# A change to a kernel

A Trainium2 kernel in Tile. Each change is traced through the code before it is run; then its result is given, and at the end why.

## The inputs

From the reference program:

~~~python
D_MODEL = 2048
BATCH = 1
SEQ = 256
DEPTH = 2
N_MIXERS = 2
N_MLA_LAYERS = (DEPTH + 1) // 2
N_SSM_LAYERS = DEPTH // 2
D_FF = 4 * D_MODEL
RMS_EPS = 1e-6
MLA_HEADS = 16
QK_NOPE_DIM = 128
QK_ROPE_DIM = 64
QK_HEAD_DIM = QK_NOPE_DIM + QK_ROPE_DIM
V_HEAD_DIM = 128
Q_LORA_RANK = 512
KV_LORA_RANK = 512
MLA_IN_DIM = Q_LORA_RANK + KV_LORA_RANK + QK_ROPE_DIM
ROPE_THETA = 10000.0
Q_BLOCK = 128
SSM_EXPAND = 2
SSM_D_INNER = SSM_EXPAND * D_MODEL
SSM_HEAD_DIM = 64
SSM_HEADS = SSM_D_INNER // SSM_HEAD_DIM
SSM_GROUPS = 8
SSM_HEADS_PER_GROUP = SSM_HEADS // SSM_GROUPS
SSM_STATE = 128
SSM_CONV_WIDTH = 4
SSM_CHUNK = 256
SSM_CONV_DIM = SSM_D_INNER + 2 * SSM_GROUPS * SSM_STATE
SSM_IN_DIM = SSM_D_INNER + SSM_CONV_DIM + SSM_HEADS
kernel_name = "hybrid_mla_mamba2_sqrelu_trunk"
~~~

The reference program's inputs, by name, type and shape:

~~~text
x: float32 [1, 256, 2048]
positions: int32 [1, 256]
mix_norm_g: float32 [2, 2048]
mlp_norm_g: float32 [2, 2048]
mlp_w_in: float32 [2, 2048, 8192]
mlp_w_out: float32 [2, 8192, 2048]
mla_w_in: float32 [1, 2048, 1088]
mla_q_norm_g: float32 [1, 512]
mla_w_uq: float32 [1, 512, 3072]
mla_kv_norm_g: float32 [1, 512]
mla_w_ukv: float32 [1, 512, 4096]
mla_qk_norm_q: float32 [1, 192]
mla_qk_norm_k: float32 [1, 192]
mla_w_o: float32 [1, 2048, 2048]
ssm_w_in: float32 [1, 2048, 10304]
ssm_conv_w: float32 [1, 4, 6144]
ssm_conv_b: float32 [1, 6144]
ssm_dt_bias: float32 [1, 64]
ssm_a_log: float32 [1, 64]
ssm_d: float32 [1, 64]
ssm_norm_g: float32 [1, 4096]
ssm_w_out: float32 [1, 4096, 2048]
~~~

## The kernel

This version passes the check below. Parts that the changes do not touch are left out, as marked.

~~~python
import math
from contextlib import ExitStack
import numpy as np
import concourse.bacc as bacc
import concourse.bass as bass
import concourse.tile as tile
from concourse import bass_utils, mybir
F32 = mybir.dt.float32
F32R = mybir.dt.float32r
I32 = mybir.dt.int32
AF = mybir.ActivationFunctionType
ALU = mybir.AluOpType
AX = mybir.AxisListType
PSUM = bass.MemoryType.PSUM
P = 128
S = 256
D = 2048
FF = 8192
EPS = 1e-6
HEADS = 16
UNITS = 8
HD = 192
GROUPS = 8
SCALE = HD ** -0.5
NEG = -1.0e30
# ... lines 26 to 32 stand in the diff
    rest, parts = 1 / (2 * pi), []
    for _ in range(5):
        e = math.floor(math.log2(float(rest)))
        step = Fraction(2) ** (e - 11)
        part = (rest / step).__floor__() * step
        parts.append(float(part))
        rest -= part
    return parts
class Unit:
    def __init__(self, key, nk, n, loads, make):
        self.key, self.nk, self.n, self.loads, self.make = key, nk, n, loads, make
class Load:
    def __init__(self, pool, src):
        self.pool, self.src, self.tile = pool, src, None
class Flow:
    def __init__(self, nc, pools, seq, ahead):
        self.nc, self.pools, self.ahead = nc, pools, ahead
        self.units = [u for entry in seq for u in entry(self)]
        self.loaded, self.done, self.at = 0, 0, 0
# ... lines 52 to 64 left out
    def halves(self, raw, n, step=None):
        nc = self.nc
        h = self.pools["wh"].tile([P, 1024], F32R, tag="wh", name=f"wh{self.done}")
        lo = self.pools["wl"].tile([P, 1024], F32R, tag="wl", name=f"wl{self.done}")
# ... lines 69 to 89 left out
    def next(self, key):
        j, u = self.at, self.units[self.at]
        assert u.key == key, (u.key, key)
        self.load(j + 1 + self.ahead[0])
        self.convert(j + 1 + self.ahead[1])
        self.at += 1
        return u, self.split.pop(j)
# ... lines 97 to 107 left out
def classical(key, src, nk=4, n=512):
# ... lines 109 to 119 left out
def part(key, src):
    def units(flow):
        ld = Load("raw", src)
        return [Unit(key, 2, 512, [ld], lambda: flow.halves(ld.tile, 1024))]
    return units
# ... lines 125 to 131 left out
        add = lambda out, a, b: nc.vector.tensor_tensor(st[out].tile, st[a].tile, st[b].tile, ALU.add)
# ... lines 133 to 157 left out
class Trunk:
# ... lines 159 to 170 left out
        self.queue, self.pump = [], None
# ... lines 172 to 176 left out
    def banks(self, ctx, *sizes):
        pools = [ctx.enter_context(self.tc.tile_pool(name=name, bufs=n, space=PSUM, reuse_waits="tile"))
                 for name, n in zip(("acc", "sm", "yp"), sizes)]
        self.acc, self.sm, self.yp = pools * 3 if len(pools) == 1 else pools
    def ps(self, pool, name):
        return pool.tile([P, 512], F32, tag=pool.name, name=self.name(name))
    def later(self, n, fn):
        self.queue.append([n, fn])
    def tick(self):
        ready = []
        for e in self.queue:
            e[0] -= 1
        ready = [e for e in self.queue if e[0] < 0]
        self.queue = [e for e in self.queue if e[0] >= 0]
        for e in ready:
            e[1]()
        if self.pump:
            self.pump()
# ... lines 195 to 197 left out
    def stat(self, n):
        return self.st.tile([P, 16], F32, tag="st", name=self.name("st"))[:, :n]
    def scratch(self):
        return self.s2.tile([P, 512], F32, tag="s2", name=self.name("s2"))
    def acc_tile(self):
        return self.ps(self.acc, "acc")
    def bank(self, wide=True):
        if wide == "acc":
            return self.acc_tile()
        self.nsm += 1
        if wide and self.nsm % 2:
            return self.ps(self.yp, "yp")
        return self.ps(self.sm, "sm")
    def ktile(self, pool, dt=F32R):
        return pool.tile([P, 4, 256], dt, tag=pool.name, name=self.name(pool.name))
    def rsqrt(self, ssq, n, width, eps=EPS, scale=None):
        nc = self.nc
        r = self.stat(n)
        if width:
            ssq, v = self.stat(n), ssq
            nc.gpsimd.tensor_scalar(ssq, v, 1.0 / width, eps, ALU.mult, ALU.add)
        nc.gpsimd.tensor_tensor(r, ssq, self.mhalf[:, :n], ALU.pow)
        return r
    def square_sum(self, src, acc, scale=1.0):
        n = src.shape[-1]
        junk = self.scratch()
        self.nc.scalar.activation(junk[:, :n], src, AF.Square, scale=scale, accum_out=acc)
    def split_out(self, h, lo, src):
        self.nc.scalar.activation(h, src, AF.Copy)
        self.nc.vector.tensor_tensor(lo, src, h.bitcast(F32), ALU.subtract)
    def transposes(self, src, h, lo, t, wide=True):
        sl = slice(t * P, (t + 1) * P)
        self.transposed(src, h[:, :, sl], lo[:, :, sl], wide)
    def transposed(self, src, h, lo, wide=True):
# ... lines 232 to 235 left out
    def block(self, keys, lhs, n=512, accs=None, first=True, last=True, mid=()):
        nc = self.nc
        if accs is None:
            accs = [self.acc_tile() for _ in range(2)]
        kt = 0
        for ik, key in enumerate(keys):
            for nk, wh, wl, end in self.flow.piece(key):
                en = last and ik == len(keys) - 1 and end
                for q in range(nk):
                    for t in range(2):
                        ah, al = lhs(kt + q, t)
                        nc.tensor.matmul(accs[t][:, :n], ah, wh[:, q, :], start=first and kt + q == 0, stop=False)
                        nc.tensor.matmul(accs[t][:, :n], al, wh[:, q, :], start=False, stop=False)
                for q in range(nk):
                    for t in range(2):
                        nc.tensor.matmul(accs[t][:, :n], lhs(kt + q, t)[0], wl[:, q, :], start=False, stop=en and q == nk - 1)
                kt += nk
                if not end:
                    for fn in mid:
# ... lines 255 to 260 stand in the diff
        acc = self.bank(False)
        for kt in range(16):
            for i in range(2):
                nc.tensor.matmul(acc[:, :256], w[kt // 8][:, kt % 8], tiles[kt // 4][i][:, kt % 4],
                                 start=kt == 0 and i == 0, stop=kt == 15 and i == 1)
        s = self.scratch()
        nc.vector.tensor_copy(s[:, :256], acc[:, :256])
        def fold():
            b = self.bank(False)
            for t in range(2):
                nc.tensor.matmul(b[:, t * 64:(t + 1) * 64], s[:, t * P:(t + 1) * P], self.cst[:, C_SEL:C_SEL + 64],
                                 start=True, stop=True)
            then(b)
        self.later(lag, fold)
        self.tick()
    def from_tiles(self, tiles, off=0):
        def lhs(kt, t):
            h, lo = tiles[(kt + off) // 4]
            sl = slice(t * P, (t + 1) * P)
            return h[:, (kt + off) % 4, sl], lo[:, (kt + off) % 4, sl]
        return lhs
    def boundary_begin(self, gain, by_tile=False):
        self.nx = {} if by_tile else [None] * 4
        self.by_tile = by_tile
        self.nx_ssq = self.stat(8)
        self.nx_gain = gain
    def gain_tile(self, src):
        t = self.gb.tile([P, 512], F32, tag="gb", name=self.name("gb"))
        self.nc.sync.dma_start(t, src)
        return t
    def finalize(self, nb, accs, wide=True):
        nc = self.nc
        g = self.gain_tile(self.nx_gain[nb])
        if not self.by_tile:
            self.nx[nb] = (self.ktile(self.xtp), self.ktile(self.xtp))
        elif nb % 2 == 0:
            for t in range(2):
                self.nx[nb // 2, t] = [self.ktile(self.xtp).rearrange("p a b -> p (a b)").rearrange("p (k n) -> p k n", n=P)
                                       for _ in range(2)]
        for t in range(2):
            if self.by_tile:
                h, lo = (v[:, 4 * (nb % 2):4 * (nb % 2) + 4] for v in self.nx[nb // 2, t])
            else:
                h, lo = (v[:, :, t * P:(t + 1) * P] for v in self.nx[nb])
            x = self.x[t][nb]
            nc.vector.tensor_tensor(x, accs[t], x, ALU.add)
            xg = self.scratch()
            nc.vector.tensor_tensor(xg, x, g, ALU.mult)
            self.square_sum(x, self.nx_ssq[:, t * 4 + nb:t * 4 + nb + 1])
            self.later(0, lambda h=h, lo=lo, xg=xg: self.transposed(xg, h, lo, wide))
    def boundary_end(self):
        self.xT = self.nx
        self.set_rstd(self.nx_ssq)
# ... lines 314 to 317 left out
        keep = self.rs_pool[self.phase % 2]
# ... lines 319 to 321 left out
        self.rs = [keep[:, t:t + 1] for t in range(2)]
        self.rsh = [keep[:, 2 + t:3 + t] for t in range(2)]
    def add_residual(self, nb, accs):
        for t in range(2):
            x = self.x[t][nb]
            self.nc.vector.tensor_tensor(x, accs[t], x, ALU.add)
    def start(self, seq):
        nc, d = self.nc, self.d
        self.flow = Flow(nc, self.wp, seq, (6, 3))
        cst = self.c.tile([P, C_END], F32, name="cst")
        self.cst = cst
        self.ident = cst[:, C_ID:C_ID + P]
# ... lines 334 to 336 left out
        bank = self.ps(self.sm, "warmed")
        for _ in range(WARM):
# ... lines 339 to 353 left out
        self.rs_pool = [self.c.tile([P, 4], F32, name=f"rs{i}") for i in range(2)]
        self.phase = 0
        self.xT = [(self.ktile(self.xtp), self.ktile(self.xtp)) for _ in range(4)]
# ... lines 357 to 375 left out
        ssq = self.stat(8)
# ... lines 377 to 384 left out
        for n, at in enumerate(X_AT):
            self.later(at, lambda n=n: stats(n))
    def mlp(self, layer, gain):
        with ExitStack() as ctx:
            self.banks(ctx, 4, 2, 2)
            mp = ctx.enter_context(self.tc.tile_pool(name="mlp", bufs=1, reuse_waits="tile"))
            for name, n in (("rx", 4), ("ry", 1)):
                self.flow.pools[name] = ctx.enter_context(self.tc.tile_pool(name=name, bufs=n, reuse_waits="tile"))
# ... lines 393 to 396 left out
        f, S = {}, {}
# ... lines 398 to 425 left out
    def mlp_body(self, mp, layer, gain):
        nc = self.nc
        xa, rs = self.xT, self.rs
        us = {}
        def hidden(r, pp, j, t):
# ... lines 431 to 433 left out
            h, lo = us[pp, j]
# ... lines 435 to 439 left out
        def lhs_x(kt, t):
            return [v[:, kt % 8] for v in xa[kt // 8, t]]
        def lhs_u(pp):
            return self.from_tiles([us[pp, 0], us[pp, 1]])
        S, steps = self.combinations(mp, xa)
        S["M1"], S["N4"], S["M2"] = xa[0, 0], xa[1, 1], xa[1, 0]
        out, bank, v, count = {}, {}, {}, {}
        due = []
        at = [0.0, 0.0]
        def when(us, fn):
            due.append((at[0] + us, fn))
        def move(us):
            at[0] += us
            for e in [e for e in due if e[0] <= at[0]]:
                due.remove(e)
                e[1]()
        def turn(r, p, j, t, us):
            fn = hidden(r, p, j, t)
            at[1] = max(at[0] + us, at[1] + TR_GAP)
# ... lines 459 to 474 stand in the diff
            nc.scalar.activation(r, r, AF.Relu, scale=rs[t])
            return r
        def after(name, p):
            if name == "M1":
                v["m1"] = self.scratch()
                nc.scalar.activation(v["m1"], bank["M1"], AF.Copy)
            elif name in ("N5", "N6"):
# ... lines 482 to 484 left out
                w, c, e = (self.scratch() for _ in range(3))
                sub(w, bank["N6"], v["m1"])
                plus(c, bank["N5"], w)
                plus(w, bank["N7"], w)
                plus(e, bank["N7"], c)
# ... lines 490 to 494 left out
            elif name == "M2":
                plus(v["m1"], bank["M2"], v["m1"])
                turn(relu_in_place(v["m1"], 0), p, 0, 0, TR[2])
            elif name == "N3":
                plus(v["c"], bank["N3"], v["c"])
                turn(relu_in_place(v["c"], 0), p, 1, 0, TR[3])
        tokens = plan()
        inside = False
        when(5, steps[0])
        when(10, steps[1])
        for tok in tokens:
            key = (tok[0], layer) + tok[1:]
            if tok[0] == "s":
                _, p, name, d = tok
                if not inside:
                    inside = True
                    self.flow.ahead = (6, 3)
                if count.setdefault(name, 0) % 4 == 0:
# ... lines 513 to 519 stand in the diff
                move(1.36)
            elif tok[0] == "c":
# ... lines 522 to 528 stand in the diff
                    if j:
                        when(3, steps[2])
                if o % 2:
                    self.tick()
                move(2.72)
            else:
# ... lines 535 to 541 stand in the diff
        move(1e9)
        assert not self.queue
        if gain is not None:
            self.boundary_begin(gain)
        for nb in range(4):
            keys = [("mo", layer, 7, nb, q) for q in range(2)]
            if gain is None and nb == 3:
                self.last_block(keys, lhs_u(7))
                break
            accs = self.block(keys, lhs_u(7))
            if gain is not None:
                self.finalize(nb, accs)
            else:
                for t in range(2):
                    self.result(t, nb, slice(0, 512), accs[t])
        if gain is not None:
# ... lines 558 to 562 left out
    def last_block(self, keys, lhs):
        units = [(wh, wl) for key in keys for nk, wh, wl, end in self.flow.piece(key)]
        for t, cols in ((0, slice(0, 512)), (1, slice(0, 256)), (1, slice(256, 512))):
            acc = self.acc_tile()
            for i, (wh, wl) in enumerate(units):
                for q in range(2):
                    ah, al = lhs(2 * i + q, t)
# ... lines 570 to 642 left out
        ssq = self.stat(2)
# ... lines 644 to 655 left out
    def mla(self, gain):
        nc, d = self.nc, self.d
        with ExitStack() as ctx:
            mp = ctx.enter_context(self.tc.tile_pool(name="mla", bufs=1, reuse_waits="tile"))
            self.mla_body(mp, gain)
    def mla_body(self, mp, gain):
# ... lines 662 to 665 left out
        def setup():
            nc.gpsimd.memset(mask[:, P:256], 0.0)
            for o in (0, 256):
                nc.scalar.activation(mask[:, o:o + P], self.cst[:, C_MQ:C_MQ + P], AF.Copy)
            self.rope_tables(mp)
        self.later(2, setup)
        xT = self.from_tiles(self.xT)
        accs = self.block([("ain", "c", q) for q in range(4)], xT)
        for fn in self.latent(accs, d["kvg"], ckv):
            self.later(3, fn)
        accs = self.block([("ain", "q", q) for q in range(4)], xT)
# ... lines 677 to 692 left out
        U = [dict() for _ in range(UNITS)]
# ... lines 694 to 808 left out
        lhs = self.from_tiles(oT)
        wo = lambda nb, qs: [("wo", q, nb) for q in qs]
        def wob(nb, q, accs=None):
# ... lines 812 to 852 left out
        self.finalize(0, a0)
        wob(1, 3, a1)
        self.finalize(1, a1)
        for nb in (2, 3):
            self.finalize(nb, self.block(wo(nb, range(4)), lhs))
        self.boundary_end()
    def ssm(self, gain):
        with ExitStack() as ctx:
            self.banks(ctx, 4, 2, 2)
            sp = ctx.enter_context(self.tc.tile_pool(name="ssm", bufs=1, reuse_waits="tile"))
            dp = ctx.enter_context(self.tc.tile_pool(name="cum", bufs=1, space=bass.MemoryType.DRAM))
# ... lines 864 to 934 stand in the diff
            nc.vector.tensor_tensor(z, s, s, ALU.mult)
            nc.vector.tensor_scalar(q, z, 1.0 / 17, None, ALU.mult)
            for c in (15, 13, 11, 9, 7, 5, 3):
                nc.vector.scalar_tensor_tensor(q, q, 1.0 / c, z, ALU.add, ALU.mult)
# ... lines 939 to 1109 stand in the diff
TR = (10, 8, 7, 7, 5)
TR_GAP = 4
PAUSE = 2.7
def merged(p, blocks):
    main = [(n, d) for d in range(4) for n in ("M1", "N7", "N5", "N6") if n != "N5" or d not in LATE5]
    late = [(n, d) for d in range(4) for n in ("N5", "N4") if n == "N4" or d in LATE5]
# ... lines 1116 to 1120 left out
    t = work = 0.0
    rest, done, out = -9.0, {}, []
    def ready(n, d):
        if n in ("N4", "N5"):
            return t >= done.get(("N6", d), 1e9) + 12 or (n, d) in main
# ... lines 1126 to 1130 left out
    while main or late or second or units:
        op = next((q for q in (late, main, second) if q and ready(*q[0])), None)
        filler = t >= rest and len(units) > (4 if p == 7 and op else 0)
        if filler and (op is None or work > t * ve / pe - 2):
            b, o = units.pop(0)
            out.append(b + (o,))
            t, work = t + 2.72, work + 1.22
            if not units or units[0][0] != b:
                rest, work = t + (PAUSE if b[0] == "o" else 10), work + 1.37
        else:
# ... lines 1141 to 1144 left out
            t, work = t + 1.36, work + (1.22 if n == "N5" and d in LATE5 else vector.get(n, 2.44))
# ... lines 1146 to 1151 left out
def plan():
    out = [("c", 0, 0, o) for o in range(8)]
    for p in range(1, 8):
        first = [(("o", p - 2, 3), 4)] if p > 1 else [(("c", 0, 1), 8)]
        out += merged(p, first + [(("o", p - 1, nb), 4) for nb in range(4 if p == 7 else 3)])
    return out
def sequence(d):
    seq = []
    add = lambda *a: seq.append(classical(*a))
# ... lines 1161 to 1176 left out
    def mlp(i):
        mi, mo = d[f"mi{i}"], d[f"mo{i}"]
        unit = [seven(i, p, mi) for p in range(8)]
        for tok in plan():
            if tok[0] == "s":
                seq.append(lambda flow, t=tok: [unit[t[1]](flow, *t[2:])])
            else:
                kind, p, j, o = tok
                src = mi[o // 2, 2 * p + j] if kind == "c" else mo[2 * p + o // 2, j]
                seq.append(part((kind, i) + tok[1:], src[:, (o % 2) * 1024:(o % 2) * 1024 + 1024]))
        for nb in range(4):
            for q in range(2):
# ... lines 1189 to 1211 stand in the diff
    with ExitStack() as ctx:
        ctx.enter_context(tc.manual_schedule(engines={mybir.EngineType.PE}))
        k = Trunk(tc, ctx, d, out)
        with ExitStack() as front:
            k.banks(front, 8)
            k.start(sequence(d))
# ... lines 1218 to 1222 left out
def pieces(w, n=512):
    K, N = w.shape
    return np.ascontiguousarray(w.reshape(K // 512, 4, P, N // n, n).transpose(0, 3, 2, 1, 4)).reshape(K // 512, N // n, P, 4 * n)
def narrow(w):
    return np.ascontiguousarray(w.reshape(16, P, 64).transpose(1, 0, 2)).reshape(P, 1024)
def rows(v, n):
    return np.ascontiguousarray(np.broadcast_to(v.reshape(-1, 1, n), (v.size // n, P, n)))
def kernel(x, positions, mix_norm_g, mlp_norm_g, mlp_w_in, mlp_w_out,
# ... lines 1231 to 1238 left out
    a["xT"] = np.ascontiguousarray(x.T.reshape(4, 4, P, S).transpose(0, 2, 1, 3))
    a["pos"] = np.ascontiguousarray(f(positions).reshape(2, P).T)
# ... lines 1241 to 1244 left out
    kv = f(mla_w_ukv)[0].reshape(512, UNITS, 2, 2, P).transpose(0, 1, 3, 2, 4).reshape(512, 4096)
# ... lines 1246 to 1248 left out
        a[f"mi{i}"] = pieces(f(mlp_w_in)[i])
        a[f"mo{i}"] = pieces(f(mlp_w_out)[i])
    a["si"] = pieces(wi[:, :10240])
    a["sidt"] = narrow(wi[:, 10240:])
    a["so"] = pieces(f(ssm_w_out)[0])
    a["g"] = np.stack([rows(f(mlp_norm_g)[0], 512), rows(f(mix_norm_g)[1], 512), rows(f(mlp_norm_g)[1], 512)])
# ... lines 1255 to 1261 stand in the diff
    inv = (10000.0 ** (-np.arange(0, 64, 2, dtype=np.float64) / 64)).astype(np.float32)
    rep = lambda v: np.broadcast_to(f(v).reshape(1, -1), (P, f(v).size))
    cw = f(ssm_conv_w)[0].reshape(4, 48, P).transpose(2, 1, 0).reshape(P, 192)
# ... lines 1265 to 1271 stand in the diff
    out = nc.dram_tensor("out", (S, D), F32, kind="ExternalOutput").ap()
    with tile.TileContext(nc) as tc:
        trunk(tc, d, out)
    res = bass_utils.run_bass_kernel_spmd(nc, [a], core_ids=[0])
    return res.results[0]["out"].reshape(1, S, D)
~~~

## The check

Each version is built for the chip and then run in the instruction-level simulator with its race detector on. The run must end, and the outputs must be finite and agree with the reference within bounds. A version can fail by a data race, a semaphore race, a deadlock, NaN or inf, wrong values, a read of memory that it has not written, or a refusal by the build. The simulator fills memory that was never written with NaN and refuses most reads of bytes that still belong to an earlier tile. Tile gives a tile its slot at its first write; tiles of one tag take their slots in the order in which the code first writes them, while other ready work may be reordered; a deadlock over slots is found when the kernel is built.

## Change 1, to the kernel above

~~~diff
--- before.py
+++ after.py
@@ -26,7 +26,7 @@
 LEAST = -3.0e38
 MAGIC = 12582912.0
 C_ID, C_G0, C_GQ, C_GK, C_MQ, C_TRI, C_SEL = 0, 128, 144, 336, 528, 656, 784
-C_INV, C_DTB, C_ALOG, C_CW, C_CB, C_END = 848, 880, 944, 1008, 1200, 1248
+C_INV, C_DTB, C_ALOG, C_CW, C_CB, C_DSK, C_END = 848, 880, 944, 1008, 1200, 1248, 1312
 def inv_two_pi_parts():
     from fractions import Fraction
     pi = Fraction(3141592653589793238462643383279502884197169399375105820974944592307816406286, 10 ** 75)
@@ -255,6 +255,17 @@
                         fn()
             self.tick()
         return accs
+    def products(self, accs, key, lhs, kt, first, last):
+        nc = self.nc
+        u, (h, lo) = self.flow.next(key)
+        for q in range(2):
+            k = 2 * kt + q
+            wh, wl = h[:, q * 512:(q + 1) * 512], lo[:, q * 512:(q + 1) * 512]
+            for t, b in enumerate(accs):
+                ah, al = lhs(k, t)
+                nc.tensor.matmul(b, ah, wh, start=first and q == 0, stop=False)
+                nc.tensor.matmul(b, ah, wl, start=False, stop=False)
+                nc.tensor.matmul(b, al, wh, start=False, stop=last and q == 1)
     def narrow_block(self, key, tiles, then, lag=1):
         nc = self.nc
         w = [t.rearrange("p (k n) -> p k n", n=P) for t in self.flow.next(key)[1]]
@@ -459,16 +470,6 @@
             due.append((at[1], lambda: fn(False)))
         def pair_of_banks(pool):
             return [pool.tile([P, 512], F32, tag=pool.name, name=self.name(pool.name)) for _ in range(2)]
-        def products(accs, key, lhs, kt, first, last):
-            u, (h, lo) = self.flow.next(key)
-            for q in range(2):
-                k = 2 * kt + q
-                wh, wl = h[:, q * 512:(q + 1) * 512], lo[:, q * 512:(q + 1) * 512]
-                for t, b in enumerate(accs):
-                    ah, al = lhs(k, t)
-                    nc.tensor.matmul(b, ah, wh, start=first and q == 0, stop=False)
-                    nc.tensor.matmul(b, ah, wl, start=False, stop=False)
-                    nc.tensor.matmul(b, al, wh, start=False, stop=last and q == 1)
         sub = lambda o, a, b: nc.vector.tensor_tensor(o, a, b, ALU.subtract)
         plus = lambda o, a, b: nc.vector.tensor_tensor(o, a, b, ALU.add)
         def relu_in_place(r, t):
@@ -513,7 +514,7 @@
                     pool = self.sm if name == "N7" else self.acc
                     bank[name] = pool.tile([P, 512], F32, tag=pool.name, name=self.name("st"))
                 count[name] += 1
-                products([bank[name]], key, lambda k, t: [x[:, k] for x in S[name]], d,
+                self.products([bank[name]], key, lambda k, t: [x[:, k] for x in S[name]], d,
                          count[name] % 4 == 1, count[name] % 4 == 0)
                 if count[name] % 4 == 0:
                     after(name, p)
@@ -522,7 +523,7 @@
                 _, p, j, o = tok
                 if o == 0:
                     out["c"] = pair_of_banks(self.yp if j else self.acc)
-                products(out["c"], key, lhs_x, o, o == 0, o == 7)
+                self.products(out["c"], key, lhs_x, o, o == 0, o == 7)
                 if o == 7:
                     for t in range(2):
                         turn(relu(out["c"][t], t), p, j, t, TR[4])
@@ -535,7 +536,7 @@
                 _, p, nb, o = tok
                 if o == 0:
                     out[nb] = pair_of_banks(self.yp)
-                products(out[nb], key, lhs_u(p), o, o == 0, o == 3)
+                self.products(out[nb], key, lhs_u(p), o, o == 0, o == 3)
                 if o == 3:
                     self.add_residual(nb, out.pop(nb))
                 move(2.72)
@@ -864,71 +865,108 @@
             self.ssm_body(sp, dp, gain)
     def ssm_body(self, sp, dp, gain):
         nc, d, cst = self.nc, self.d, self.cst
-        xT = self.from_tiles(self.xT)
-        rs, rsh = self.rs, self.rsh
-        rs2 = self.rs_pool[(self.phase - 1) % 2][:, 0:2]
-        tri = sp.tile([P, 256], F32, name="tri")
-        aneg = sp.tile([P, 64], F32, name="aneg")
+        lhs_x = self.from_tiles(self.xT)
+        xT, rs = self.xT, self.rs
         dt = sp.tile([P, 2, 64], F32, name="dt")
         cumT = sp.tile([P, 2, 64], F32, name="cumT")
         edge = sp.tile([P, 2, 64], F32, name="edge")
         cumD = dp.tile([32, 2 * S], F32, name="cumD")
-        cb = [None] * GROUPS
-        fm = {}
-        xg, xd = [None] * GROUPS, [None] * GROUPS
-        yps = {}
-        early = [True]
-        hq, ready, gated = [], set(), set()
-        def setup():
-            nc.vector.tensor_copy(tri[:, 0:P], cst[:, C_TRI:C_TRI + P])
-            nc.gpsimd.memset(tri[:, P:256], 1.0)
-            nc.scalar.activation(aneg, cst[:, C_ALOG:C_ALOG + 64], AF.Exp)
-        self.later(0, setup)
-        def conv(ev, ct, dst, lag, after):
+        cb, fm, xg, xd, yT, ws = {}, {}, {}, {}, {}, {}
+        waiting, ready, gated = [], set(), set()
+        at, due = [0.0, 0.0], []
+        count = [0]
+        def when(us, fn):
+            count[0] += 1
+            due.append((at[0] + us, count[0], fn))
+        def small(us, fn, gap=2.6):
+            at[1] = max(at[0] + us, at[1] + gap)
+            when(at[1] - at[0], fn)
+        def move(us):
+            at[0] += us
+            while due and min(due)[0] <= at[0]:
+                e = min(due)
+                due.remove(e)
+                e[2]()
+        heads_of = lambda v: v.rearrange("p (h f) -> p h f", h=8)
+        spread = lambda v, g: v[:, 8 * g:8 * g + 8].unsqueeze(2).to_broadcast([P, 8, 64])
+        diagonal = lambda: cst[:, C_TRI:C_TRI + P]
+        def evac(accs):
+            ev = []
+            for t in range(2):
+                e = self.scratch()
+                nc.scalar.activation(e, accs[t], AF.Copy, scale=rs[t])
+                ev.append(e)
+            return ev
+        def conv(ev, ct, dst, after):
             def half(j):
-                b = self.bank(early[0])
+                b = self.ps(self.sm, "sm")
                 for k in range(2):
                     for t in range(2):
                         o = k * 256 + t * P
                         nc.tensor.transpose(b[:, o:o + P], ev[t][:, (2 * j + k) * P:(2 * j + k + 1) * P], self.ident)
+                at[0] += 0.45
                 a = self.scratch()
                 for k in range(2):
                     c = ct + 2 * j + k
                     wc = lambda i: cst[:, C_CW + 4 * c + i:C_CW + 4 * c + i + 1]
-                    s, o = b[:, k * 256:(k + 1) * 256], a[:, k * 256:(k + 1) * 256]
-                    nc.scalar.activation(o, s, AF.Identity, bias=cst[:, C_CB + c:C_CB + c + 1], scale=wc(3))
+                    v, o = b[:, k * 256:(k + 1) * 256], a[:, k * 256:(k + 1) * 256]
+                    nc.scalar.activation(o, v, AF.Identity, bias=cst[:, C_CB + c:C_CB + c + 1], scale=wc(3))
                     for i in (2, 1, 0):
                         m = 3 - i
-                        nc.vector.scalar_tensor_tensor(o[:, m:256], s[:, 0:256 - m], wc(i), o[:, m:256], ALU.mult, ALU.add)
-                th = self.scratch()
-                nc.scalar.activation(th, a, AF.Tanh, scale=0.5)
-                nc.vector.scalar_tensor_tensor(dst(j), th, 1.0, a, ALU.add, ALU.mult)
-            self.later(lag, lambda: half(0))
-            self.later(lag + 1, lambda: half(1))
-            if after:
-                self.later(lag + 5, after)
-        def evac(accs):
-            ev = []
-            for t in range(2):
-                e = self.scratch()
-                nc.scalar.activation(e, accs[t], AF.Copy, scale=rs[t])
-                ev.append(e)
-            return ev
-        def bc_block(name, i):
-            accs = self.block([("si", name, i, q) for q in range(4)], xT)
+                        nc.vector.scalar_tensor_tensor(o[:, m:256], v[:, 0:256 - m], wc(i), o[:, m:256], ALU.mult, ALU.add)
+                nc.scalar.activation(dst(j, a), a, AF.Silu)
+                if j:
+                    after()
+            small(2.5, lambda: half(0))
+            small(2.5, lambda: half(1), 4.0)
+        def bc_done(name, i, accs):
             t = self.ktile(self.k4, F32)
             fm[name, i] = t
+            def after():
+                if ("B", i) in fm and ("C", i) in fm and name == "C":
+                    for g in range(4 * i, 4 * i + 4):
+                        small(7, lambda g=g: cb_group(g))
             conv(evac(accs), (32 if name == "B" else 40) + 4 * i,
-                 lambda j: t[:, 2 * j:2 * j + 2].rearrange("p a b -> p (a b)"), 0, None)
-        def dt_block():
-            self.narrow_block(("si", "dt", 0, 0), self.xT, dt_chain)
+                 lambda j, a: t[:, 2 * j:2 * j + 2].rearrange("p a b -> p (a b)"), after)
+        def cb_group(g):
+            B, C = fm["B", g // 4][:, g % 4], fm["C", g // 4][:, g % 4]
+            b = self.ps(self.sm, "sm")
+            nc.tensor.matmul(b[:, 0:256], B[:, 0:P], C, start=True, stop=True)
+            nc.tensor.matmul(b[:, 256:384], B[:, P:256], C[:, P:256], start=True, stop=True)
+            at[0] += 0.65
+            t = sp.tile([P, 3, P], F32, name=f"cb{g}")
+            for i in range(2):
+                nc.vector.tensor_tensor(t[:, i], b[:, 2 * i * P:2 * i * P + P], diagonal(), ALU.mult)
+            nc.scalar.activation(t[:, 2], b[:, P:256], AF.Copy)
+            cb[g] = t
+        def dt_products():
+            w = [t.rearrange("p (k n) -> p k n", n=P) for t in self.flow.next(("si", "dt", 0, 0))[1]]
+            acc = self.ps(self.sm, "sm")
+            for kt in range(16):
+                for i in range(2):
+                    nc.tensor.matmul(acc[:, :256], w[kt // 8][:, kt % 8], xT[kt // 4][i][:, kt % 4],
+                                     start=kt == 0 and i == 0, stop=kt == 15 and i == 1)
+            v = self.scratch()
+            nc.vector.tensor_copy(v[:, :256], acc[:, :256])
+            def fold():
+                b = self.ps(self.sm, "sm")
+                for t in range(2):
+                    nc.tensor.matmul(b[:, t * 64:(t + 1) * 64], v[:, t * P:(t + 1) * P], cst[:, C_SEL:C_SEL + 64],
+                                     start=True, stop=True)
+                dt_chain(b)
+            small(3, fold)
         def dt_chain(b):
-            v, e, s, z, q = (sp.tile([P, 2, 64], F32, name=f"dt{i}") for i in range(5))
+            work = self.scratch()
+            v, e, z, q = (work[:, i * P:(i + 1) * P].rearrange("p (t h) -> p t h", t=2) for i in range(4))
             for t in range(2):
                 nc.vector.scalar_tensor_tensor(v[:, t], b[:, t * 64:(t + 1) * 64], rs[t], cst[:, C_DTB:C_DTB + 64],
                                                ALU.mult, ALU.add)
+            more = self.scratch()
+            s, la = (more[:, i * P:(i + 1) * P].rearrange("p (t h) -> p t h", t=2) for i in range(2))
+            aneg = more[:, 256:320]
             nc.scalar.activation(e, v, AF.Abs)
             nc.scalar.activation(e, e, AF.Exp, scale=-1.0)
+            nc.scalar.activation(aneg, cst[:, C_ALOG:C_ALOG + 64], AF.Exp)
             nc.vector.tensor_scalar(s, e, 2.0, None, ALU.add)
             nc.vector.reciprocal(s, s)
             nc.vector.tensor_tensor(s, s, e, ALU.mult)
@@ -939,171 +977,197 @@
             nc.vector.scalar_tensor_tensor(q, q, 1.0, s, ALU.add, ALU.mult)
             nc.vector.tensor_scalar(v, v, 0.0, None, ALU.max)
             nc.vector.scalar_tensor_tensor(dt, q, 2.0, v, ALU.mult, ALU.add)
-            la = sp.tile([P, 2, 64], F32, name="la")
             for t in range(2):
                 nc.vector.scalar_tensor_tensor(la[:, t], dt[:, t], -1.0, aneg, ALU.mult, ALU.mult)
-            cum = sp.tile([64, S], F32, name="cum")
+            ones = self.scratch()
+            nc.gpsimd.memset(ones[:, 0:P], 1.0)
+            keep = self.scratch()
+            cum = keep[:64, 0:256]
             def cums():
-                b = self.bank(False)
-                nc.tensor.matmul(b[:64, 0:256], la[:, 0], tri, start=True, stop=False)
-                nc.tensor.matmul(b[:64, P:256], la[:, 1], tri[:, 0:P], start=False, stop=True)
+                b = self.ps(self.sm, "sm")
+                nc.tensor.matmul(b[:64, 0:P], la[:, 0], diagonal(), start=True, stop=True)
+                nc.tensor.matmul(b[:64, P:256], la[:, 0], ones[:, 0:P], start=True, stop=False)
+                nc.tensor.matmul(b[:64, P:256], la[:, 1], diagonal(), start=False, stop=True)
+                at[0] += 0.7
                 nc.scalar.activation(cum, b[:64, 0:256], AF.Copy)
                 nc.scalar.dma_start(cumD.rearrange("a (b s) -> (a b) s", b=2), cum)
-                self.later(0, back)
+                small(2, back)
             def back():
-                b = self.bank(False)
+                b = self.ps(self.sm, "sm")
                 for t in range(2):
                     nc.tensor.transpose(b[:, t * 64:(t + 1) * 64], cum[:, t * P:(t + 1) * P], self.ident[:64, :64])
-                nc.tensor.matmul(b[:, 128:192], tri[:, P:256], la[:, 0], start=True, stop=True)
+                nc.tensor.matmul(b[:, 128:192], ones[:, 0:P], la[:, 0], start=True, stop=True)
+                at[0] += 0.4
                 nc.vector.tensor_copy(cumT.rearrange("p t h -> p (t h)"), b[:, 0:128])
                 for t in range(2):
                     nc.vector.tensor_tensor(edge[:, t], b[:, 128:192], cumT[:, t], ALU.subtract)
                 nc.scalar.activation(edge[:, 0], edge[:, 0], AF.Exp)
                 nc.scalar.activation(edge[:, 1], edge[:, 1], AF.Exp, scale=-1.0)
                 nc.vector.tensor_tensor(edge[:, 0], edge[:, 0], dt[:, 0], ALU.mult)
-                nc.vector.tensor_scalar(edge[:, 1], edge[:, 1], 2.0, None, ALU.mult)
-            self.later(2, cums)
-        def cb_group(g):
-            B, C = fm["B", g // 4][:, g % 4], fm["C", g // 4][:, g % 4]
-            b = self.bank(early[0])
-            nc.tensor.matmul(b[:, 0:256], B[:, 0:P], C, start=True, stop=True)
-            nc.tensor.matmul(b[:, 256:384], B[:, P:256], C[:, P:256], start=True, stop=True)
-            t = sp.tile([P, 3, P], F32, name=f"cb{g}")
-            for i in range(2):
-                nc.vector.scalar_tensor_tensor(t[:, i], b[:, 2 * i * P:2 * i * P + P], 0.125, tri[:, 0:P], ALU.mult, ALU.mult)
-            nc.scalar.activation(t[:, 2], b[:, P:256], AF.Copy, scale=0.125)
-            cb[g] = t
-        def x_block(g):
-            accs = self.block([("si", "x", g, q) for q in range(4)], xT)
+            small(8, cums)
+        def x_done(g, accs):
+            fmx = [None, None]
             ev = evac(accs)
-            fmx = [None, None]
-            def dst(j):
-                fmx[j] = self.scratch()
-                return fmx[j]
-            def back():
-                xg[g], xd[g] = [], []
-                heads_of = lambda v: v.rearrange("p (h f) -> p h f", h=8)
-                spread = lambda v: v[:, 8 * g:8 * g + 8].unsqueeze(2).to_broadcast([P, 8, 64])
-                dg = self.gain_tile(d["dsk"][g])
+            xg[g], xd[g] = [None, None], [None, None]
+            def dst(j, a):
+                fmx[j] = a
+                return a
+            def back(t):
+                b = self.ps(self.sm, "sm")
+                for k in range(4):
+                    o = (k % 2) * 256 + t * P
+                    nc.tensor.transpose(b[:, k * P:(k + 1) * P], fmx[k // 2][:, o:o + P], self.ident)
+                at[0] += 0.45
+                x = sp.tile([P, 512], F32, tag="xtm", name=f"xtm{g}_{t}", bufs=XTM)
+                nc.scalar.activation(x, b, AF.Copy)
+                w = sp.tile([P, 512], F32, tag="xd", name=f"xd{g}_{t}", bufs=XD)
+                nc.vector.tensor_tensor(heads_of(w), heads_of(x), spread(dt[:, t], g), ALU.mult)
+                xg[g][t], xd[g][t] = x, w
+                if t == 0:
+                    xw = self.scratch()
+                    nc.gpsimd.tensor_tensor(heads_of(xw), heads_of(x), spread(edge[:, 0], g), ALU.mult)
+                    small(6, lambda: across(xw))
+                nc.gpsimd.tensor_tensor(heads_of(x), heads_of(x), spread(cst[:, C_DSK:C_DSK + 64], g), ALU.mult)
+                if t:
+                    waiting.append(g)
+                    if len(waiting) == 1:
+                        heads(g)
+            def across(xw):
+                b = self.ps(self.sm, "sm")
+                nc.tensor.matmul(b, cb[g][:, 2], xw, start=True, stop=True)
+                at[0] += 0.9
+                far = self.scratch()
+                nc.vector.tensor_tensor(heads_of(far), heads_of(b), spread(edge[:, 1], g), ALU.mult)
+                nc.gpsimd.tensor_tensor(xg[g][1], xg[g][1], far, ALU.add)
+            def after():
+                small(7, lambda: back(0))
+                small(7, lambda: back(1))
+            conv(ev, 4 * g, dst, after)
+        def heads(g):
+            cm = []
+            for i in range(4):
+                m = sp.tile([P, 2, 2, P], F32, tag="cm", name=f"cm{g}_{i}", bufs=4)
+                nc.sync.dma_start(m.rearrange("p a t n -> p (a t n)"), cumD[4 * g + i:4 * g + i + 1].to_broadcast([P, 2 * S]))
+                cm.append(m)
+            def exponent(i):
+                for k in range(2):
+                    for t in range(2):
+                        h = 8 * g + 2 * i + k
+                        nc.scalar.activation(cm[i][:, k, t], cm[i][:, k, t], AF.Relu, bias=cumT[:, t, h:h + 1], scale=-1.0)
+            def decay():
+                for m in cm:
+                    nc.scalar.activation(m, m, AF.Exp, scale=-1.0)
+                scores = cb[g][:, 0:2].rearrange("p t n -> p (t n)").unsqueeze(1).to_broadcast([P, 2, 2 * P])
+                for m in cm:
+                    v = m.rearrange("p a t n -> p a (t n)")
+                    nc.vector.tensor_tensor(v, v, scores, ALU.mult)
+                small(8, product)
+            def product():
+                y = [self.ps(self.sm, "y") for t in range(2)]
                 for t in range(2):
-                    b = self.bank(False)
-                    for k in range(4):
-                        o = (k % 2) * 256 + t * P
-                        nc.tensor.transpose(b[:, k * P:(k + 1) * P], fmx[k // 2][:, o:o + P], self.ident)
-                    x = sp.tile([P, 512], F32, tag="xtm", name=f"xtm{g}_{t}", bufs=6)
-                    nc.scalar.activation(x, b, AF.Copy)
-                    xg[g].append(x)
-                    w = sp.tile([P, 512], F32, tag="xd", name=f"xd{g}_{t}", bufs=4)
-                    nc.vector.tensor_tensor(heads_of(w), heads_of(x), spread(dt[:, t]), ALU.mult)
-                    xd[g].append(w)
-                for i in range(0, 8, 2):
-                    hq.append((g, i))
-                xw = self.scratch()
-                nc.gpsimd.tensor_tensor(heads_of(xw), heads_of(xg[g][0]), spread(edge[:, 0]), ALU.mult)
+                    for i in range(8):
+                        o = slice(i * 64, (i + 1) * 64)
+                        nc.tensor.matmul(y[t][:, o], cm[i // 2][:, i % 2, t], xd[g][t][:, o], start=True, stop=True)
+                at[0] += 1.8
+                at[1] = max(at[1], at[0])
                 for t in range(2):
-                    nc.gpsimd.tensor_tensor(xg[g][t], xg[g][t], dg, ALU.mult)
-                def across():
-                    b = self.bank(False)
-                    nc.tensor.matmul(b, cb[g][:, 2], xw, start=True, stop=True)
-                    far = self.scratch()
-                    nc.vector.tensor_tensor(heads_of(far), heads_of(b), spread(edge[:, 1]), ALU.mult)
-                    nc.gpsimd.tensor_tensor(xg[g][1], xg[g][1], far, ALU.add)
-                self.later(1, across)
-            conv(ev, 4 * g, dst, 0, back)
-        turns = [0]
-        def pump():
-            turns[0] += 1
-            if hq and (len(hq) > HEAD_BACKLOG or turns[0] % 2):
-                heads(*hq.pop(0))
-        def heads(g, i):
-            h = 8 * g + i
-            m = sp.tile([P, 2, 2, P], F32, tag="cm", name=f"cm{h}", bufs=4)
-            nc.sync.dma_start(m.rearrange("p a t n -> p (a t n)"), cumD[h // 2:h // 2 + 1].to_broadcast([P, 2 * S]))
-            for k in range(2):
-                for t in range(2):
-                    nc.scalar.activation(m[:, k, t], m[:, k, t], AF.Relu, bias=cumT[:, t, h + k:h + k + 1], scale=-1.0)
-            nc.scalar.activation(m, m, AF.Exp, scale=-1.0)
-            v = m.rearrange("p a t n -> p a (t n)")
-            scores = cb[g][:, 0:2].rearrange("p t n -> p (t n)").unsqueeze(1).to_broadcast([P, 2, 2 * P])
-            nc.vector.tensor_tensor(v, v, scores, ALU.mult)
-            def product():
-                if i == 0:
-                    yps[g] = [self.ps(self.yp, "y") for t in range(2)]
-                y = yps[g]
-                for k in range(2):
-                    o = slice((i + k) * 64, (i + k + 1) * 64)
-                    for t in range(2):
-                        nc.tensor.matmul(y[t][:, o], m[:, k, t], xd[g][t][:, o], start=True, stop=True)
-                if i == 6:
-                    for t in range(2):
-                        x = xg[g][t]
-                        nc.vector.scalar_tensor_tensor(x, x, 0.5, y[t], ALU.mult, ALU.add)
-                    self.later(0, lambda: ready.add(g))
-            self.later(1, product)
-        yT = [None] * GROUPS
-        def z_block(g):
-            accs = self.block([("si", "z", g, q) for q in range(4)], xT)
+                    nc.vector.tensor_tensor(xg[g][t], xg[g][t], y[t], ALU.add)
+                waiting.pop(0)
+                if waiting:
+                    heads(waiting[0])
+                def done():
+                    ready.add(g)
+                    gate(g)
+                when(2, done)
+            for i in range(4):
+                when(3 + 2.2 * i, lambda i=i: exponent(i))
+            when(11, decay)
+        def z_done(g, accs):
+            ws[g] = []
+            for t in range(2):
+                w = self.scratch()
+                nc.scalar.activation(w, accs[t], AF.Silu, scale=rs[t])
+                ws[g].append(w)
+            gate(g)
+        def gate(g):
+            if g not in ready or g not in ws:
+                return
             ng = self.gain_tile(d["sng"][g])
             ssq = self.stat(2)
-            ws = []
-            for t in range(2):
-                w = self.scratch()
-                nc.scalar.activation(w, accs[t], AF.Tanh, scale=rsh[t])
-                nc.vector.scalar_tensor_tensor(w, w, 1.0, accs[t], ALU.add, ALU.mult)
-                ws.append(w)
+            for t in range(2):
+                x = xg[g][t]
+                nc.gpsimd.tensor_tensor(x, ws[g][t], x, ALU.mult)
+                self.square_sum(x, ssq[:, t:t + 1])
+            r = self.rsqrt(ssq, 2, 512)
             yT[g] = (self.ktile(self.k4), self.ktile(self.k4))
-            def gate():
-                if g not in ready:
-                    self.later(0, gate)
-                    return
-                for t in range(2):
-                    x = xg[g][t]
-                    nc.gpsimd.tensor_tensor(x, ws[t], x, ALU.mult)
-                    self.square_sum(x, ssq[:, t:t + 1], scale=rs[t])
-                rr = self.rsqrt(ssq, 2, 512, 4 * EPS)
-                r = self.stat(2)
-                nc.vector.tensor_tensor(r, rr, rs2, ALU.mult)
-                for t in range(2):
-                    nc.vector.scalar_tensor_tensor(ws[t], xg[g][t], r[:, t:t + 1], ng, ALU.mult, ALU.mult)
-                    self.later(0, lambda t=t: self.transposes(ws[t], yT[g][0], yT[g][1], t, False))
-                self.later(0, lambda: gated.add(g))
-            self.later(1, gate)
-        def o_block(i, nb):
-            assert 2 * i in gated and 2 * i + 1 in gated
-            return self.block([("so", 2 * i + q, nb) for q in range(2)], self.from_tiles(yT[2 * i:2 * i + 2]))
-        bc_block("B", 0)
-        dt_block()
-        bc_block("B", 1)
-        bc_block("C", 0)
-        bc_block("C", 1)
-        for g in range(GROUPS):
-            self.later(2 + g % 2 + 4 * (g // 2), lambda g=g: cb_group(g))
-        self.pump = pump
-        for step in SSM_ORDER:
-            kind, i = step[0], int(step[1])
-            if step == "x2":
-                early[0] = False
-            if kind == "x":
-                x_block(i)
-            elif kind == "z":
-                z_block(i)
-            elif i < 3:
-                for nb in range(4) if len(step) == 2 else ((0, 1) if step[2] == "a" else (2, 3)):
-                    self.add_residual(nb, o_block(i, nb))
+            for t in range(2):
+                nc.vector.scalar_tensor_tensor(ws[g][t], xg[g][t], r[:, t:t + 1], ng, ALU.mult, ALU.mult)
+            def turn(t):
+                sl = slice(t * P, (t + 1) * P)
+                b = self.ps(self.sm, "sm")
+                for j in range(4):
+                    nc.tensor.transpose(b[:, j * P:(j + 1) * P], ws[g][t][:, j * P:(j + 1) * P], self.ident)
+                at[0] += 0.45
+                self.split_out(yT[g][0][:, :, sl], yT[g][1][:, :, sl], b.rearrange("p (k n) -> p k n", k=4))
+            small(10, lambda: turn(0))
+            small(10, lambda: turn(1))
+            small(12, lambda: gated.add(g))
+        done = {"B": lambda i, a: bc_done("B", i, a), "C": lambda i, a: bc_done("C", i, a), "x": x_done, "z": z_done}
+        accs = None
+        for tok in ssm_plan():
+            kind = tok[0]
+            if kind == "dt":
+                dt_products()
+                move(3.9)
+            elif kind == "o":
+                _, i, nb, o = tok
+                if o == 0:
+                    assert 2 * i in gated and 2 * i + 1 in gated, (tok, at[0], gated)
+                    out = [self.ps(self.yp, "so") for _ in range(2)]
+                self.products(out, ("so", i, nb, o), self.from_tiles(yT_of(yT, i)), o, o == 0, o == 3)
+                if o == 3:
+                    self.add_residual(nb, out)
+                move(2.72)
             else:
-                self.boundary_begin(gain, True)
-                for pair in ((0, 1), (2, 3)):
-                    accs = {}
-                    for nb in pair:
-                        accs[nb] = self.block([("so", 6, nb)], self.from_tiles(yT[6:8]), last=False)
-                    for nb in pair:
-                        self.block([("so", 7, nb)], self.from_tiles(yT[7:8]), accs=accs[nb], first=False)
-                        self.finalize(nb, accs[nb], False)
-                self.boundary_end()
+                _, name, i, o = tok
+                if o == 0:
+                    accs = [self.acc_tile() for _ in range(2)]
+                self.products(accs, ("si", name, i, o), lhs_x, o, o == 0, o == 7)
+                if o == 7:
+                    done[name](i, accs)
+                move(2.72)
+        while due:
+            assert at[0] < 1e6
+            move(max(0.0, min(due)[0] - at[0]))
+        assert len(gated) == GROUPS
+        self.boundary_begin(gain, True)
+        for pair in ((0, 1), (2, 3)):
+            accs = {}
+            for nb in pair:
+                accs[nb] = self.block([("so", 6, nb)], self.from_tiles(yT_of(yT, 3)), last=False)
+            for nb in pair:
+                self.block([("so", 7, nb)], self.from_tiles([yT[7]]), accs=accs[nb], first=False)
+                self.finalize(nb, accs[nb], False)
+        self.boundary_end()
+def yT_of(yT, i):
+    return [yT[2 * i], yT[2 * i + 1]]
+XTM, XD = 6, 4
+def ssm_plan():
+    out = []
+    for step in SSM_ORDER:
+        if step == "dt0":
+            out.append(("dt",))
+            continue
+        kind, i = step[0], int(step[1])
+        if kind == "o":
+            for nb in range(4) if len(step) == 2 else [int(c) for c in step[2:]]:
+                out += [("o", i, nb, o) for o in range(4)]
+        else:
+            out += [("u", kind, i, o) for o in range(8)]
+    return out
 X_AT = (1, 2, 3, 3)
-HEAD_BACKLOG = 2
-SSM_ORDER = ["x0", "x1", "x2", "z0", "x3", "z1", "x4", "z2", "o0", "x5", "z3", "x6", "z4", "o1",
-             "x7", "z5", "z6", "o2a", "z7", "o2b", "o3"]
+SSM_ORDER = ["B0", "dt0", "C0", "x0", "x1", "B1", "C1", "z0", "z1", "x2", "x3", "o0", "z2", "z3", "x4", "x5", "o1",
+             "z4", "z5", "x6", "x7", "o201", "z6", "z7", "o223"]
 B12 = "raw"
 WARM = 7
 LATE5 = ()
@@ -1189,23 +1253,18 @@
                 add(("mo", i, 7, nb, q), mo[14 + q, nb])
     mlp(0)
     col = lambda name, i: {"z": 0, "x": 8, "B": 16, "C": 18}[name] + i
-    si = lambda name, i: [add(("si", name, i, q), d["si"][q, col(name, i)]) for q in range(4)]
-    si("B", 0)
-    add(("si", "dt", 0, 0), d["sidt"], 16, 64)
-    si("B", 1), si("C", 0), si("C", 1)
     so = lambda k, nb: add(("so", k, nb), d["so"][k, nb])
-    for step in SSM_ORDER:
-        kind, i = step[0], int(step[1])
-        if kind in "xz":
-            si(kind, i)
-        elif i < 3:
-            for nb in range(4) if len(step) == 2 else ((0, 1) if step[2] == "a" else (2, 3)):
-                so(2 * i, nb), so(2 * i + 1, nb)
+    for tok in ssm_plan():
+        if tok[0] == "dt":
+            add(("si", "dt", 0, 0), d["sidt"], 16, 64)
         else:
-            for pair in ((0, 1), (2, 3)):
-                for k in (6, 7):
-                    for nb in pair:
-                        so(k, nb)
+            kind, name, i, o = tok
+            src = d["so"][2 * name + o // 2, i] if kind == "o" else d["si"][o // 2, col(name, i)]
+            seq.append(part((("so",) if kind == "o" else ("si",)) + (name, i, o), src[:, (o % 2) * 1024:(o % 2) * 1024 + 1024]))
+    for pair in ((0, 1), (2, 3)):
+        for k in (6, 7):
+            for nb in pair:
+                so(k, nb)
     mlp(1)
     return seq
 def trunk(tc, d, out):
@@ -1255,7 +1314,6 @@
     a["qg"] = rows(f(mla_q_norm_g)[0], 512)[0]
     a["kvg"] = rows(f(mla_kv_norm_g)[0], 512)[0]
     a["sng"] = rows(f(ssm_norm_g)[0], 512)
-    a["dsk"] = rows(np.repeat(f(ssm_d)[0], 64), 512)
     one = np.ones((P, P), np.float32)
     upper = np.triu(one, 1)
     sel = np.concatenate([np.eye(64, dtype=np.float32)] * 2, 0)
@@ -1265,7 +1323,7 @@
     a["cst"] = np.ascontiguousarray(np.concatenate([
         np.eye(P, dtype=np.float32), f(mix_norm_g)[0].reshape(16, P).T, rep(f(mla_qk_norm_q)[0]), rep(f(mla_qk_norm_k)[0]),
         upper * np.float32(NEG), np.triu(one), sel, rep(inv), rep(f(ssm_dt_bias)[0]),
-        rep(f(ssm_a_log)[0]), cw, f(ssm_conv_b)[0].reshape(48, P).T], axis=1, dtype=np.float32))
+        rep(f(ssm_a_log)[0]), cw, f(ssm_conv_b)[0].reshape(48, P).T, rep(f(ssm_d)[0])], axis=1, dtype=np.float32))
     assert a["cst"].shape[1] == C_END
     nc = bacc.Bacc("TRN2", target_bir_lowering=False, num_devices=1, dynamic_dma_scratch_size=4096)
     d = {k: nc.dram_tensor(k, v.shape, I32 if k == "pos" else F32, kind="ExternalInput").ap() for k, v in a.items()}
~~~

### Trace

1. The diff, hunk by hunk.
- Constants: `C_DSK` = 1248 and `C_END` = 1312 are added; `cst` grows by 256 bytes per partition.
- `products` moves from a closure in `mlp_body` to a method; three call sites gain `self.`.
- `ssm_body` is rewritten. It has a local clock `at`/`due`, tokens from `ssm_plan()`, banks of `acc`, `sm`, `yp`, scratch tag `s2`, `k4` tiles, and `sp` tags `xtm` (6), `xd` (4), `cm` (4). `Tanh` forms become `Silu`. `dsk` tiles become a `cst` slice.
- `SSM_ORDER` changes and `yT_of`, `ssm_plan`, `XTM`, `XD` are new.
- `sequence` emits the SSM weights of the `"u"` and `"o"` tokens as half pieces through `part`.
- `a["dsk"]` goes; `rep(f(ssm_d)[0])` joins `cst`.

2. Constants. The columns before are `C_CW` 1008 + 192 = 1200 and `C_CB` 1200 + 48 = 1248, and 64 heads of `ssm_d` end at 1312. The builder's `assert a["cst"].shape[1] == C_END` holds. The load of `cst` is in left-out lines.

3. Do weight keys and data agree? Token `("u","B",0,o)` gives key `("si","B",0,o)` and source `d["si"][o // 2, 16]`, columns `(o % 2) * 1024`. `products` uses k = 2o, 2o+1: o=0 gives 0,1; o=3 gives 6,7 from row block 1, second half; o=7 gives 14,15. For `("o",2,0,3)`, the source is `d["so"][5, 0]`, second half, and the lhs k = 6,7 lies in `yT[5]`. Both sides walk the same `ssm_plan()`. The tail order is (6,0),(6,1),(7,0),(7,1), as the blocks ask. These agree.

4. Scale factors. Old B, C and x were each twice SiLU, hence 0.125, the 0.5 and the doubled edge. The new ones are exact: scores are `b` times the triangle, `x` times D, `far` with the plain edge, and the add of `y`. The gate is `Silu(acc * rs)`, so `rs2` and `4 * EPS` fall away. `Silu` is an activation function the Trainium skill (ScalarE: Activation LUTs) lists. The arithmetic holds.

5. Does `cums` lose bits when one group starts beside another? Columns 0:128 finish with `start=True, stop=True`. Then 128:256 starts, which by the Trainium skill (PSUM) clears bits and not data over the bank, and its second product adds. Columns 0:128 get no further addition, so this is right. `la`, `s`, `aneg` take columns 128:256, 0:128, 256:320 of one scratch, with no overlap.

6. The local clock, first trips. B0's o=7 is issued at 19.04. `half(0)` is due at 21.54 and `half(1)` at 25.54. `dt_products` sets `fold` near 28.1, `cums` runs near 37.4 and `back` near 40.9. x0 is done near 72, and its `back(0)` comes after 80, later than `dt`, `edge` and the `cb_group` calls starting at 62.8. `across` is placed at `at[1] + 2.6` or more, after `back(1)`, so `xg[g][1]` exists. `product` is later still. No tile is missing there.

7. Slots in the middle. `xtm` holds three groups: x3's first tile needs x0's, and z0 is gated before x2 begins. `xd` holds two groups: x2 needs `product(0)`, which is about 24 after `heads(0)`, long before. `cm` takes four per group, and the next `heads` starts after `product`. `y` takes both `sm` banks, and each other `sm` tile is evacuated in its own function. The last `o` tokens need groups 4 and 5 gated, and z5 precedes x6 and x7. The `s2` and `k4` counts are in left-out lines.

8. What waits went with the removed blocks? The old body ran `self.block(...)` for every unit, and `block` ends each piece with `self.tick()`. The new loop calls `self.products` and `move`. `products` has no tick, and `move` drains only the local `due`. Is anything in `self.queue` on entry to `ssm_body`?

9. The end of `mlp_body` for layer 0 runs `accs = self.block(keys, lhs_u(7))` then `self.finalize(nb, accs)` for nb 0 to 3. `finalize` ends with `self.later(0, lambda h=h, lo=lo, xg=xg: self.transposed(xg, h, lo, wide))` for t=0 and t=1. For nb=0 the entries fire at the ticks of nb=1's block, and likewise for 1 and 2. For nb=3 no block follows, so two entries stay. They are the sole writers of `self.nx[3]`, the two `ktile`s holding k-tiles 12 to 15 of the normalised input.

10. Could `boundary_end` empty the queue? Its printed lines are `self.xT = self.nx` and `self.set_rstd(self.nx_ssq)`; lines 314 to 317, 319 to 321 and 558 to 562 are left out. Printed code points the other way: in `mlp_body` nothing is put in the queue before the tail, yet the `"c"` branch keeps `if o % 2: self.tick()` and later `assert not self.queue`. That tick serves entries left by the previous boundary. The old SSM had its ticks through `block`. `ssm()` itself prints no tick before `ssm_body`.

11. Follow B0. o=0 reads `xT[0]` k 0,1; o=3 reads `xT[1]`; o=5 reads `xT[2]` k 10,11, all written. o=6 computes k = 12 and 13: `tiles[12 // 4]` is `xT[3]`, both `h` and `lo`. No instruction traced so far writes them. The same holds for o=7, for `dt_products` at kt 12 to 15, and for all x, z, C units. The first tick is in the tail's `self.block([("so", 6, nb)], ...)`, where the two transposes are traced at last, after every reader.

12. TensorE is under `manual_schedule`, so its code order stands: the transposes come after the reads. Tile records a read with no earlier writer, so no semaphore saves it; the tile has no slot at that point since its first write lies later. The read therefore meets never-written bytes or an earlier tile's bytes. The two `xg` scratches stay held for the whole SSM too, which lowers the free `s2` slots and makes a slot deadlock a secondary possibility.

13. Weighing. Layout, keys, factors and clock order close. The lost tick is deterministic unless a left-out line drains the queue at the boundary, which the printed tick in the `"c"` branch argues against. The first effect is the B0 product at o=6 reading `xT[3]` before it is written. A build-time complaint or slot deadlock from the same cause is the next likeliest form. The forecast is a read of unwritten memory.

Verdict before the run: it reads memory that it has not written, or goes out of bounds (chance of passing: 27 in 100).

### Result

The version read memory that it had not written, or went out of bounds.

~~~text
RuntimeError: Attempt to read data for sbuf tensor xt_669_8715 (id: 1661) accessed memory that's potentially conflicting with
  - xt_444_3550 (line 212, 
~~~

## Trying a fix

Steps 8 to 12 found this fault. The refused `xt_669_8715` is likely a tile of `self.nx[3]`; line 212 and `xt_444_3550`, where the message is cut, name the conflicting earlier tile. Ticks must return before B0's o=6; the `"u"` branch serves every unit.

~~~diff
--- before.py
+++ after.py
@@ -1134,4 +1134,6 @@
                     accs = [self.acc_tile() for _ in range(2)]
                 self.products(accs, ("si", name, i, o), lhs_x, o, o == 0, o == 7)
+                if o % 2:
+                    self.tick()
                 if o == 7:
                     done[name](i, accs)
~~~

The first tick now follows o=1 of B0 and traces both transposes and their splits before o=6 and before `dt_products`. They take one `yp` and one `sm` bank, both idle then, and release the two scratches early. Later ticks find an empty queue. The order of slots in `s2` changes, and the first refusal may have hidden a fault in the rewritten body, but the build already passed its slot check once, so a pass is likely. Chance of passing: 85 in 100.

The patched version passed the check.

The run confirms that ticks in the `"u"` branch cure the read; the version was not run on a chip. Nothing of the rewrite is given up. One `self.tick()` before the token loop would also issue both closures. "serves every unit" is too wide: the `"dt"` and `"o"` tokens have their own branches. One `yp` and one `sm` bank, and an empty queue at later ticks, are guesses resting on left-out lines.

## Why change 1 failed

The deciding rule comes from the code: a queued closure issues nothing until a `tick()`. The old SSM was protected because `self.block` ends each key with one, so the tick after B0's first key traced the transposes before its fourth key read `xT[3]`.

A chip would be harmed (not run): the Trainium skill says matmuls start and complete in program order, so the products would consume stale bytes that the later transposes cannot mend.

The trace in hindsight. The forecast was right. Steps 8 to 11 decided it. Step 8 is inexact in two details: the old body did not run `self.block` for every unit, since the dt unit ran `self.narrow_block`; and `block` ticks once per key, after its loop over `self.flow.piece(key)`, not once per piece of that loop. The times hold on recount: B0's `o` = 7 is issued at 7 × 2.72 = 19.04, `half(1)` is due at 25.54, and `cb_group` starts at 62.76. Step 10 rested partly on left-out lines around `boundary_end`, and steps 2 and 7 left the `cst` load and the `s2` and `k4` counts open. The failing run with the passing patched version settles that nothing drained the queue. It also settles step 12's either-or: the message speaks of a conflict with an earlier tile. The slot deadlock ranked second there was not met, and the patched version has no such entries held through the SSM.

To carry over. When a loop built on a helper that also drains a deferred queue is rewritten without that helper, list the closures still queued on entry and find the first drain before the first read of what they write.
